# A change to a kernel

A Trainium2 kernel in raw Bass. Each change is traced through the code before it is run; then its result is given, and at the end why.

## The inputs

From the reference program:

~~~python
D_MODEL = 1024
BATCH = 1
SEQ = 256
DEPTH = 2
PLE_DIM = 256
R_HEADS = 4
R_DK = 64
R_DV = 128
R_CHUNK = 128
ROPE_BASE = 10000.0
M_HEADS = 4
M_DK = 64
M_DV = 128
M_CHUNK = 64
M_CONV = 4
AB_MIX = R_HEADS * R_DV + M_HEADS * M_DV
AB_SIZES = (R_HEADS * R_DK, R_HEADS * R_DK, R_HEADS * R_DV, R_HEADS * R_DV,
            M_HEADS * M_DK, M_HEADS * M_DK, M_HEADS * M_DV, M_HEADS * M_DV,
            M_HEADS, M_HEADS)
AB_COLS = sum(AB_SIZES)
N_HEADS = 16
N_KV_GROUPS = 2
HEAD_DIM = 64
CMP_BLOCK = 32
CMP_STRIDE = 16
CMP_HIDDEN = 256
SLC_BLOCK = 64
N_SELECT = 16
WINDOW = 512
Q_BLOCK = 128
NSA_SIZES = (N_HEADS * HEAD_DIM,) + (N_KV_GROUPS * HEAD_DIM,) * 6 + (N_HEADS * 3,)
NSA_COLS = sum(NSA_SIZES)
D_FF = 2816
FFN_CONV = 3
NEG = -1e30
BIG = 1e30
EPS = 1e-6
GRID_W = 64
CTX_LEN = 256
N_EVEN = (DEPTH + 1) // 2
N_ODD = DEPTH // 2
FOURIER_GROUPS = 4
FOURIER_GROUP_DIM = 128
FOURIER_WIDTH = FOURIER_GROUPS * FOURIER_GROUP_DIM
CONV_GROUPS = 4
CONV_WIDTH = 512
def setup_inputs(seed=0):
    out = dict(first_inputs(seed))
    for name, value in second_inputs(seed + 1).items():
        if name != "x":
            out[name + "_2"] = value
    return out
def setup_inputs(seed=0):
    import zlib
    import numpy as np
    out = dict(_drawn_inputs(seed))
    spreads = {}
    factors = {'ab_conv_b': 4.736,
     'ab_ret_norm_g': 5.344,
     'ab_ig_b': 8.0,
     'ab_m_norm_g': 5.768,
     'nsa_norm_g': 7.436,
     'nsa_q_norm_g': 8.0,
     'nsa_k_norm_g': 8.0,
     'nsa_cmp_pos_k': 8.0,
     'nsa_gate_b': 6.603,
     'ffn_norm_g': 2.882,
     'ffn_conv_b': 4.158,
     'ple_norm_g': 4.304,
     'ple_gate_norm_g': 8.0,
     'ctx_2': 13.323,
     'b_mod_2': 5.339,
     'norm_mix_g_2': 7.407,
     'norm_ffn_g_2': 36.559,
     'q_norm_g_2': 64.0,
     'k_norm_g_2': 64.0,
     'sink_logit_2': 8.0,
     'b_router_g_2': 57.612,
     'b_router_e_2': 64.0,
     'nsa_cmp_pos_v': 5.985,
     'c_ctx_2': 2.701}
    for name, (base, spread) in spreads.items():
        noise = np.random.default_rng([zlib.crc32(name.encode()), seed]).standard_normal(out[name].shape)
        drawn = base * np.exp(spread * noise) if base else spread * noise
        out[name] = __import__('jax').numpy.asarray(drawn.astype(out[name].dtype))
    for name, factor in factors.items():
        out[name] = (out[name] * factor).astype(out[name].dtype)
    return out
~~~

## The kernel

This version passes the check below. Parts that the changes do not touch are left out, as marked.

~~~python
from contextlib import ExitStack
import numpy as np
import concourse.bass as bass
from concourse import mybir
F32 = mybir.dt.float32
I32 = mybir.dt.int32
U32 = mybir.dt.uint32
ALU = mybir.AluOpType
ACT = mybir.ActivationFunctionType
AXX = mybir.AxisListType.X
P = 128
D = 1024
# ... lines 13 to 19 left out
NE = 32
# ... lines 21 to 23 left out
PAIRS = NE // 2
# ... lines 25 to 129 left out
def build_program(nc, a, out, table, PARAM_AT, stop=None):
    ctx = ExitStack()
    with ctx:
# ... lines 133 to 162 left out
        def upto(who, key):
            return table.get((who, key), 1)
        def wait(eng, who, key):
            eng.wait_ge(sems[who], upto(who, key))
# ... lines 167 to 285 left out
        LIST = sb("token_of_slot", PAIRS, I32)
# ... lines 287 to 291 left out
        def freed(eng, tile):
            wait(eng, "dve" if tile.startswith("mod") else "pe", tile + ".used")
# ... lines 294 to 298 left out
        class Tensor:
            def __init__(self, eng):
                self.eng = eng
                self.p = Progress("pe", sems["pe"], eng, table)
                self.banks = {}
            def take(self, b, who, key):
                if b in self.banks:
                    wait(self.eng, *self.banks[b])
                self.banks[b] = (who, key)
# ... lines 308 to 348 left out
        def norm_dve(dv, p, name, tiles, g, shift=None, scaled=()):
# ... lines 350 to 353 left out
        def norm_columns(dv, p, name, tiles, g, shift=None):
# ... lines 355 to 376 left out
        def rows(te, name, t, bank, reader, n=512, c0=0, src=None, tag=None, last=False, kc=KC, k0=0, within=(-1, None)):
# ... lines 378 to 1002 left out
        def nsa_pe(te):
# ... lines 1004 to 1098 left out
            for w in range(n + 2):
# ... lines 1100 to 1116 left out
                if w >= 2:
# ... lines 1118 to 1131 left out
                    for u in range(2):
                        wait(pe, ("dve", "act")[u], f"nsa.pt{v}{u}")
# ... lines 1134 to 1349 left out
        def em_pe(te):
# ... lines 1351 to 1355 left out
            def columns(nm, b0, who):
                w = te.weights(f"em.{nm}").rearrange("p (k n) -> p k n", k=8)
                for c in range(4):
                    te.take(b0 + c, who, f"em.{nm}{c}")
# ... lines 1360 to 1397 left out
        def residual(dv, p, tag, who, src, t, n, gate, key, buf):
# ... lines 1399 to 1454 left out
        def at_pe(te):
# ... lines 1456 to 1479 left out
            for w in range(n + 2):
# ... lines 1481 to 1495 left out
                if w >= 2:
# ... lines 1497 to 1509 left out
                    for u in range(2):
                        wait(pe, ("dve", "act")[u], f"at.pt{v}{u}")
# ... lines 1512 to 1682 left out
        class Experts:
# ... lines 1684 to 1749 left out
            def sp(self, sp, tiles):
                for n in range(6 * PAIRS):
                    self.load_weights(sp, n)
                for i, (name, parts) in enumerate(tiles[:4]):
                    sp.wait_ge(sems["pe"], upto("pe", self.done_with(6 * PAIRS - MSLOTS + i)))
                    load_tile(sp, name, parts)
                sp.wait_ge(sems["dve"], upto("dve", self.L + ".over"))
                sp.wait_ge(sems["pe"], upto("pe", f"{self.L}.out1.{PAIRS - 1}"))
# ... lines 1758 to 1771 left out
            def pe_turn(self, te, c):
                pe, p, L, b = te.eng, te.p, self.L, c % 2
                pe.wait_ge(self.rows_in[b], 16 * (c // 2) + 16 * b)
                if c >= 1:
                    pe.wait_ge(sems["act"], upto("act", f"{L}.xt0.{c - 1}"))
                    pe.wait_ge(sems["dve"], upto("dve", f"{L}.xt1.{c - 1}"))
                for hf in range(2):
                    for j in range(4):
                        m = pe.transpose(PS[:, hf, P * j:P * j + P], XG[:, b, 512 * hf + P * j:512 * hf + P * j + P], ident)
                    p.step(m, f"{L}.turn{hf}.{c}")
            def pe_first(self, te):
                pe, p, L, nt = te.eng, te.p, self.L, self.nt
                pe.wait_ge(sems["dve"], upto("dve", f"{L}.sel"))
                for hf in range(2):
                    for j in range(4):
                        for t in range(nt):
                            m = pe.matmul(PS[:, hf, P * j:P * j + P], XM[:, t, 512 * hf + P * j:512 * hf + P * j + P],
                                          self.SEL[:, t].rearrange("p h r -> p (h r)"), start=t == 0, stop=t == nt - 1)
                    p.step(m, f"{L}.turn{hf}.0")
            def pe_hidden(self, te, c, q):
                pe, p, L = te.eng, te.p, self.L
                self.loaded(pe, c, q)
                if q == 0:
                    pe.wait_ge(sems["act"], upto("act", f"{L}.xt0.{c}"))
                if c >= 1:
                    wait(pe, *(("act", f"{L}.silu.{c - 1}") if q == 0 else ("dve", f"{L}.prod.{c - 1}")))
                w = [self.slot(c, q, h).rearrange("p (k n) -> p k n", k=8) for h in range(2)]
                for k in range(KC):
                    if (q, k) == (0, 4):
                        pe.wait_ge(sems["dve"], upto("dve", f"{L}.xt1.{c}"))
                    for h in range(2):
                        m = pe.matmul(PS[64 * h:64 * h + 64, 2 + q, :], XT[c % 2][k // 4][:, k % 4, 64 * h:64 * h + 64], w[h][:, k, :],
                                      start=k == 0, stop=k == KC - 1)
                p.step(m, f"{L}.hid{2 * q + 1}.{c}")
            def pe_out(self, te, c):
                pe, p, L = te.eng, te.p, self.L
                pe.wait_ge(sems["dve"], upto("dve", f"{L}.prod.{c}"))
                for j in range(4):
                    m = pe.transpose(PS[:, 4, P * j:P * j + P], HP[:, j::4], ident)
                p.step(m, f"{L}.hidt.{c}")
                self.loaded(pe, c, 2)
                pe.wait_ge(sems["act"], upto("act", f"{L}.hgt.{c}"))
                w = [self.slot(c, 2, h).rearrange("p (j n) -> p j n", j=4) for h in range(2)]
                for n in range(2):
                    if c >= 1:
                        wait(pe, *(("act", f"{L}.yb0.{c - 1}"), ("dve", f"{L}.yb1.{c - 1}"))[n])
                    for j in range(4):
                        for h in range(2):
                            m = pe.matmul(PS[64 * h:64 * h + 64, 6 + n, :], HGT[:, j, 64 * h:64 * h + 64], w[h][:, j, 512 * n:512 * n + 512],
                                          start=j == 0, stop=j == 3)
                    p.step(m, f"{L}.out{n}.{c}")
            def pe(self, te):
                pe, p, L = te.eng, te.p, self.L
                def logits(t):
                    rows(te, f"{L}.r", t, 4 + t, ("dve", f"{L}.lg{t}"), n=36, last=t == self.nt - 1)
                def token_rows(t):
                    pe.wait_ge(sems["dve"], upto("dve", f"n.{L}.ht{t}"))
                    for hf in range(2):
                        b = 2 * (t % 2) + hf
                        te.take(b, "act", f"{L}.xm{t}{hf}")
                        for j in range(4):
                            m = pe.transpose(PS[:, b, P * j:P * j + P], HT[:, 4 * hf + j, P * t:P * t + P], ident)
                        p.step(m, f"{L}.xmt{t}{hf}")
                te.norm = f"n.{L}"
                logits(0)
                if self.nt == 4:
                    norm_pe(te, f"n.{L}", (2,))
                    logits(1)
                    norm_pe(te, f"n.{L}", (3,))
                    logits(2)
                    logits(3)
                    early = 0
                else:
                    token_rows(0)
                    norm_pe(te, f"n.{L}", (1,))
                    logits(1)
                    early = 1
                for t in range(early, self.nt):
                    token_rows(t)
                nt, b = self.nt, 4
                pe.wait_ge(sems["dve"], upto("dve", f"{L}.ct"))
                te.take(b, "dve", f"{L}.rk")
                ones, blocks = cst("ones")[:, 0:P], PS[:, b, 0:32 * (nt + 1)].rearrange("p (t e) -> p t e", e=NE)
                pe.matmul(blocks, cst("before"), self.CT, start=True, stop=False)
                for t in range(nt):
# ... lines 1857 to 1866 stand in the diff
                for t, k in choices:
                    for h in range(2):
                        m = pe.matmul(PS[64 * h:64 * h + 64, 5, 0:PAIRS], self.HR[:, t, k, :], self.OHT[:, t, k, h::2],
                                      start=(t, k) == choices[0], stop=(t, k) == choices[-1])
                p.step(m, f"{L}.lists")
# ... lines 1872 to 1880 stand in the diff
                n = pe.value_load(OVF[0:1, 16:17], min_val=0, max_val=15)
                with pe.If(n > 0):
                    pe.wait_ge(self.o_rows, 16)
                    with pe.Fori(0, n) as j:
                        pe.wait_ge(self.y, j + 1)
                        pe.wait_ge(self.selected, 3 * j + 3)
                        for t in range(self.nt):
                            for h in range(2):
                                m = pe.matmul(PS[64 * h:64 * h + 64, 0, :], self.OS[:, t, :], self.OXM[:, t, 512 * h:512 * h + 512],
                                              start=t == 0, stop=t == self.nt - 1)
                        m.then_inc(self.picked, 1)
                        pe.wait_ge(self.xa, j + 1)
                        for i in range(4):
                            m = pe.transpose(PS[:, 1, P * i:P * i + P], OXA[:, P * i:P * i + P], ident)
                        m.then_inc(self.t1, 1)
                        pe.wait_ge(self.o_loaded, 48 * j + 48)
                        pe.wait_ge(self.xt, j + 1)
                        w1, w3 = [self.o_slots[i].rearrange("p (k n) -> p k n", k=8) for i in range(2)]
                        for k in range(KC):
                            pe.matmul(PS[0:64, 2, :], OXT[:, k, :], w1[:, k, :], start=k == 0, stop=k == KC - 1)
                            m = pe.matmul(PS[64:128, 2, :], OXT[:, k, :], w3[:, k, :], start=k == 0, stop=k == KC - 1)
                        m.then_inc(self.m1, 1)
                        pe.wait_ge(self.h, j + 1)
                        for i in range(4):
                            m = pe.transpose(PS[:, 4, P * i:P * i + P], OH13[:, i::4], ident)
                        m.then_inc(self.t2, 1)
                        pe.wait_ge(self.g, j + 1)
                        w2 = self.o_slots[2].rearrange("p (j n) -> p j n", j=4)
                        for i in range(4):
                            pe.matmul(PS[0:64, 6, :], OHG[:, i, :], w2[:, i, 0:512], start=i == 0, stop=i == 3)
                            m = pe.matmul(PS[64:128, 6, :], OHG[:, i, :], w2[:, i, 512:1024], start=i == 0, stop=i == 3)
                        m.then_inc(self.m2, 1)
                with pe.Else():
                    pass
                pe.wait_ge(sems["act"], upto("act", f"{L}.stored"))
            def act_xt(self, ac, p, c):
                ac.wait_ge(sems["pe"], upto("pe", f"{self.L}.turn0.{c}"))
                p.step(ac.activation(XT[c % 2][0], PS[:, 0, :].rearrange("p (j r) -> p j r", j=4), ACT.Copy), f"{self.L}.xt0.{c}")
            def act(self, ac, p, after):
                L = self.L
                norm_act(ac, p, f"n.{L}", range(self.nt), after)
                for t in range(self.nt):
                    for hf in range(2):
                        ac.wait_ge(sems["pe"], upto("pe", f"{L}.xmt{t}{hf}"))
                        p.step(ac.activation(XM[:, t, 512 * hf:512 * hf + 512], PS[:, 2 * (t % 2) + hf, :], ACT.Copy), f"{L}.xm{t}{hf}")
                ac.wait_ge(sems["dve"], upto("dve", f"{L}.gsub"))
                p.step(ac.activation(self.G2, self.G2, ACT.Exp), f"{L}.gexp")
                ac.wait_ge(sems["dve"], upto("dve", f"{L}.d"))
                p.step(ac.activation(self.g0, self.g0, ACT.Exp), f"{L}.dexp")
                self.act_xt(ac, p, 0)
                for c in range(PAIRS):
                    ac.wait_ge(sems["pe"], upto("pe", f"{L}.hid1.{c}"))
# ... lines 1933 to 1939 stand in the diff
                    ac.wait_ge(sems["pe"], upto("pe", f"{L}.out0.{c}"))
                    if c >= 1:
                        ac.wait_ge(self.y_stored[0], 16 * c)
# ... lines 1943 to 1948 stand in the diff
                    ac.wait_ge(self.y_stored[b], 16 * PAIRS)
                ac.activation(SM[0:1, 831:832], cst("ones", 1)[:, 0:1], ACT.Copy).then_inc(self.y, 1)
                ac.wait_ge(sems["dve"], upto("dve", L + ".over"))
                n = ac.value_load(OVF[0:1, 16:17], min_val=0, max_val=15)
                with ac.If(n > 0):
                    with ac.Fori(0, n) as j:
                        ac.wait_ge(self.picked, j + 1)
                        ac.activation(OXA, PS[:, 0, :], ACT.Copy).then_inc(self.xa, 1)
                        ac.wait_ge(self.t1, j + 1)
                        ac.activation(OXT.rearrange("p (h j) r -> p j h r", h=2), PS[:, 1, :].rearrange("p (j h r) -> p j h r", j=4, h=2),
                                      ACT.Copy).then_inc(self.xt, 1)
                        ac.wait_ge(self.t2, j + 1)
                        ac.activation(OHS, PS[:, 4, :].rearrange("p (j r) -> p j r", j=4)[:, :, 0:64], ACT.Silu).then_inc(self.sl, 1)
                        ac.wait_ge(self.m2, j + 1)
                        ac.activation(OYB, PS[:, 6, :], ACT.Copy).then_inc(self.y, 1)
                        ac.wait_ge(self.y, j + 2)
                        row = CAP * NE + CAP * j
                        for hf in range(2):
                            ac.dma_start(yb_dram[bass.ds(row, CAP), 512 * hf:512 * hf + 512], OYB[64 * hf:64 * hf + 64, :]).then_inc(self.o_stored, 16)
                        ac.wait_ge(self.o_stored, 32 * j + 32)
                with ac.Else():
                    pass
                p.step(ac.activation(SM[0:1, 830:831], cst("ones", 1)[:, 0:1], ACT.Copy), f"{L}.stored")
                norm_table(ac, p)
                for t in range(self.nt + 1):
                    if t < self.nt:
                        ac.wait_ge(self.gathered[t][0], 16)
                        y0 = YG[:, t, 0, :]
                        p.step(ac.activation(y0, y0, ACT.Copy, scale=GWK[:, 2 * t:2 * t + 1]), f"{L}.y0{t}")
                    if t >= 1 and self.following:
                        ac.wait_ge(sems["dve"], upto("dve", f"{L}.x{t - 1}"))
                        if t >= 3:
                            ac.wait_ge(sems["pe"], upto("pe", f"{self.following}.tr{t - 3}1"))
                        norm_act_tile(ac, p, self.following, t - 1)
            def columns(self, dv, p, t):
                norm_columns(dv, p, f"n.{self.L}", (t,), lambda t: MODC[:, self.l, t // 2, 4, :], lambda t: MODC[:, self.l, t // 2, 3, :])
            def dve_xt(self, dv, p, c):
                dv.wait_ge(sems["pe"], upto("pe", f"{self.L}.turn1.{c}"))
                p.step(dv.tensor_copy(XT[c % 2][1], PS[:, 1, :].rearrange("p (j r) -> p j r", j=4)), f"{self.L}.xt1.{c}")
            def dve(self, dv, p):
                L, nt, l = self.L, self.nt, self.l
                def do(instr, *key):
                    p.step(instr, *key)
                    p.settle()
                def logits(t):
                    dv.wait_ge(sems["pe"], upto("pe", f"{L}.r.t{t}"))
                    p.step(dv.tensor_tensor(self.LG[:, t], PS[:, 4 + t, 0:36], prm(f"b_rt{l}"), ALU.add), f"{L}.lg{t}")
                if nt == 4:
                    self.columns(dv, p, 2)
                norm_scale(dv, p, f"n.{L}", nt - 1)
                self.columns(dv, p, nt - 1)
                dv.wait_ge(sems["pe"], upto("pe", f"n.{L}.tr{nt - 1}1"))
                p.step(dv.memset(self.CT[:, nt, :], 0.0))
                for t in range(nt):
                    logits(t)
                p.settle()
                iota = cst("iota")[:, 0:NE]
                bc = lambda v, n: v.unsqueeze(2).to_broadcast([P, v.shape[1], n])
                gl, el = self.LG[:, :, 0:4], self.LG[:, :, 4:36]
                i4 = iota[:, 0:4].unsqueeze(1).to_broadcast([P, nt, 4])
                do(dv.tensor_reduce(self.gm, gl, AXX, ALU.max))
                p.step(dv.tensor_tensor(self.G2, gl, bc(self.gm, 4), ALU.subtract), f"{L}.gsub")
                do(dv.tensor_tensor(self.GO, gl, bc(self.gm, 4), ALU.is_equal))
                do(dv.scalar_tensor_tensor(out=self.GO, in0=self.GO, scalar=-64.0, in1=i4, op0=ALU.mult, op1=ALU.add))
                do(dv.tensor_reduce(self.gm, self.GO, AXX, ALU.min))
                do(dv.tensor_tensor(self.GO, self.GO, bc(self.gm, 4), ALU.not_equal))
                e4 = el.rearrange("p t (g e) -> p t g e", g=4)
                for t in range(nt):
                    p.step(dv.scalar_tensor_tensor(out=e4[:, t], in0=self.GO[:, t].unsqueeze(2).to_broadcast([P, 4, 8]), scalar=NEG,
                                                   in1=e4[:, t], op0=ALU.mult, op1=ALU.add))
                p.settle()
                for t in range(nt):
                    p.step(dv.max(self.M8[:, t], el[:, t]))
                p.settle()
                for t in range(nt):
                    p.step(dv.max_index(EIDX[:, 8 * t:8 * t + 8], self.M8[:, t], el[:, t]))
                p.settle()
                p.step(dv.tensor_copy(self.IF, EIDX[:, 0:8 * nt].rearrange("p (t n) -> p t n", t=nt)))
                do(dv.tensor_tensor(self.g0.unsqueeze(2), self.M8[:, :, 1:2], self.M8[:, :, 0:1], ALU.subtract), f"{L}.d")
                do(dv.tensor_tensor(self.OH, self.IF[:, :, 0:2].unsqueeze(3).to_broadcast([P, nt, 2, NE]),
                                    iota.unsqueeze(1).unsqueeze(1).to_broadcast([P, nt, 2, NE]), ALU.is_equal))
                do(dv.tensor_tensor(self.CT[:, 0:nt, :], self.OH[:, :, 0, :], self.OH[:, :, 1, :], ALU.add), f"{L}.ct")
                four = lambda v, n: v.unsqueeze(3).to_broadcast([P, nt, 2, n])
                row_of = lambda v, n: v[:, 0:n].unsqueeze(1).unsqueeze(1).to_broadcast([P, nt, 2, n])
                per_choice = lambda table_: table_.to_broadcast([P, nt, 2, NE])
                p.step(dv.tensor_tensor(self.OHT, self.OH, cst("token")[:, 0:nt].unsqueeze(2).unsqueeze(3).to_broadcast([P, nt, 2, NE]), ALU.mult))
                dv.wait_ge(sems["pe"], upto("pe", f"{L}.rank"))
                rank = PS[:, 4, 0:32 * nt].rearrange("p (t e) -> p t e", t=nt)
                do(dv.scalar_tensor_tensor(out=self.FIRST, in0=rank[:, :, 0:2], scalar=1.0, in1=self.CT[:, 0:nt, 0:2], op0=ALU.add, op1=ALU.mult))
                p.step(dv.tensor_tensor(self.SEL, four(self.FIRST, CAP), cst("iota")[:, 1:CAP + 1].unsqueeze(1).unsqueeze(1).to_broadcast([P, nt, 2, CAP]),
                                        ALU.is_equal), f"{L}.sel")
                do(dv.tensor_tensor(self.TM, self.OH, per_choice(rank.unsqueeze(2)), ALU.mult))
                do(dv.tensor_reduce(self.rk, self.TM, AXX, ALU.add))
                p.step(dv.tensor_tensor(self.HR, four(self.rk, CAP), row_of(cst("iota"), CAP), ALU.is_equal), f"{L}.hot")
                p.step(dv.tensor_copy(self.CNT, PS[:, 4, 32 * nt:32 * nt + 32]), f"{L}.rk")
                self.dve_xt(dv, p, 0)
                dv.wait_ge(sems["pe"], upto("pe", f"{L}.lists"))
                do(dv.tensor_scalar(LIST[:, 0:PAIRS], PS[:, 5, 0:PAIRS], float(NO_TOKEN), None, ALU.add), f"{L}.list")
                dv.wait_ge(sems["act"], upto("act", f"{L}.gexp"))
                do(dv.tensor_reduce(self.gv, self.G2, AXX, ALU.add))
                do(dv.reciprocal(self.gv, self.gv))
                dv.wait_ge(sems["act"], upto("act", f"{L}.dexp"))
                do(dv.tensor_scalar(self.tmp, self.g0, 1.0, None, ALU.add))
                do(dv.reciprocal(self.tmp, self.tmp))
                do(dv.tensor_tensor(self.tmp, self.tmp, self.gv, ALU.mult))
                do(dv.tensor_copy(self.GW[:, :, 0:1], self.tmp.unsqueeze(2)))
                do(dv.tensor_tensor(self.GW[:, :, 1:2], self.tmp.unsqueeze(2), self.g0.unsqueeze(2), ALU.mult))
                BIG = 1.5 * 2 ** 23
                c_if = self.IF[:, :, 0:2]
                p.step(dv.tensor_scalar(self.EX, self.CNT, -1.0 - (CAP - 1) / 2, 1.0 / CAP, ALU.add, ALU.mult))
                do(dv.tensor_scalar(self.qq, self.rk, -(CAP - 1) / 2, 1.0 / CAP, ALU.add, ALU.mult))
                p.step(dv.tensor_scalar(self.EX, self.EX, BIG, None, ALU.add))
                do(dv.tensor_scalar(self.qq, self.qq, BIG, None, ALU.add))
                p.step(dv.tensor_scalar(self.EX, self.EX, -BIG, 0.0, ALU.add, ALU.max))
                do(dv.tensor_scalar(self.qq, self.qq, -BIG, None, ALU.add))
                do(dv.tensor_tensor_scan(self.END, cst("ones")[:, 0:32], self.EX, 0.0, ALU.mult, ALU.add))
                do(dv.tensor_tensor(self.STA, self.END, self.EX, ALU.subtract))
                p.step(dv.tensor_tensor(self.TM, self.OH, per_choice(self.STA.unsqueeze(1).unsqueeze(1)), ALU.mult))
                p.step(dv.scalar_tensor_tensor(out=self.rk, in0=self.qq, scalar=-float(CAP), in1=self.rk, op0=ALU.mult, op1=ALU.add))
                p.step(dv.scalar_tensor_tensor(out=self.sl_, in0=self.qq, scalar=float(NE - 1), in1=c_if, op0=ALU.add, op1=ALU.subtract))
                do(dv.tensor_scalar(self.ov, self.qq, 1.0, None, ALU.min))
                do(dv.tensor_reduce(self.st, self.TM, AXX, ALU.add))
                do(dv.tensor_tensor(self.st, self.st, self.sl_, ALU.add))
                do(dv.tensor_tensor(self.st, self.st, self.ov, ALU.mult))
                do(dv.tensor_tensor(self.st, self.st, c_if, ALU.add))
                do(dv.scalar_tensor_tensor(out=self.rb, in0=self.st, scalar=float(CAP), in1=self.rk, op0=ALU.mult, op1=ALU.add))
                do(dv.tensor_copy(ROWS[:, 0:2 * nt].rearrange("p (t k) -> p t k", t=nt), self.rb), f"{L}.rows")
                dv.tensor_scalar(self.rb, self.rb, -float(CAP * NE), None, ALU.add).then_inc(self.selected, 1)
                do(dv.tensor_copy(self.EO[:, 16:17], self.END[0:1, 31:32]))
                do(dv.tensor_copy(GWK[:, 0:2 * nt].rearrange("p (t k) -> p t k", t=nt), self.GW))
                do(dv.tensor_tensor(self.EC, self.END[0:1].unsqueeze(1).to_broadcast([1, 16, 32]),
                                    iota[0:1, 0:16].unsqueeze(2).to_broadcast([1, 16, 32]), ALU.is_le))
                do(dv.tensor_reduce(self.EO[:, 0:16], self.EC, AXX, ALU.add))
                do(dv.tensor_scalar(self.EO[:, 0:16], self.EO[:, 0:16], float(NE - 1), None, ALU.min))
                do(dv.tensor_copy(OVF[0:1, 0:17], self.EO[:, 0:17]), L + ".over")
                for c in range(PAIRS):
# ... lines 2085 to 2096 stand in the diff
                        dv.wait_ge(self.selected, 3 * j + 1)
                        dv.tensor_tensor(self.ohit, four(self.rb, CAP), row_of(cst("iota"), CAP), ALU.is_equal).then_inc(self.selected, 1)
                        dv.wait_ge(self.selected, 3 * j + 2)
                        dv.tensor_tensor(self.OS, self.ohit[:, :, 0, :], self.ohit[:, :, 1, :], ALU.add).then_inc(self.selected, 1)
                        dv.tensor_scalar(self.rb, self.rb, -float(CAP), None, ALU.add).then_inc(self.selected, 1)
                        dv.wait_ge(self.m1, j + 1)
                        dv.tensor_copy(OH13, PS[:, 2, :]).then_inc(self.h, 1)
                        dv.wait_ge(self.sl, j + 1)
                        dv.tensor_tensor(OHG, OHS, PS[:, 4, :].rearrange("p (j r) -> p j r", j=4)[:, :, 64:128], ALU.mult).then_inc(self.g, 1)
                with dv.Else():
                    pass
                dv.wait_ge(gate_loaded[1 + 2 * l], 32)
                for t in range(nt + 1):
                    if t < nt:
                        y0, y1 = YG[:, t, 0, :], YG[:, t, 1, :]
                        dv.wait_ge(self.gathered[t][1], 16)
                        dv.wait_ge(sems["act"], upto("act", f"{L}.y0{t}"))
                        do(dv.scalar_tensor_tensor(out=y0, in0=y1, scalar=GWK[:, 2 * t + 1:2 * t + 2], in1=y0, op0=ALU.mult, op1=ALU.add))
                        do(dv.tensor_tensor(y0, y0, GB[:, t // 2, :], ALU.mult))
                        p.step(dv.tensor_tensor(X[:, t, :], X[:, t, :], y0, ALU.add), f"{L}.x{t}", *([L + ".end"] if t == nt - 1 else []))
                    if t >= 1 and self.following:
                        norm_scale(dv, p, self.following, t - 1)
            def pool(self, po):
                L = self.L
                for t in range(self.nt):
                    po.wait_ge(sems["act"], upto("act", f"{L}.xm{t}0"))
                    po.wait_ge(sems["act"], upto("act", f"{L}.xm{t}1"))
                    po.dma_start(xm_dram[P * t:P * t + P, :], XM[:, t, :]).then_inc(self.xm_written, 16)
                po.wait_ge(sems["dve"], upto("dve", f"{L}.list"))
                po.wait_ge(self.xm_written, 16 * self.nt)
                for c in range(1, PAIRS):
                    po.wait_ge(sems["pe"], upto("pe", f"{L}.turn1.{max(c - 2, 0)}"))
                    po.indirect_dma_start(XG[:, c % 2, :], None, xm_dram[:, :], bass.IndirectOffsetOnAxis(ap=LIST[:, c:c + 1], axis=0),
                                          bounds_check=4 * P - 1, oob_is_err=False).then_inc(self.rows_in[c % 2], 16)
                po.wait_ge(sems["dve"], upto("dve", f"{L}.rows"))
                if self.l == 0:
                    po.wait_ge(zeroed, 16 * 4)
                po.wait_ge(sems["act"], upto("act", f"{L}.stored"))
                for t in range(self.nt):
                    for k in range(2):
                        po.indirect_dma_start(YG[:, t, k, :], None, yb_dram[:, :],
                                              bass.IndirectOffsetOnAxis(ap=ROWS[:, 2 * t + k:2 * t + k + 1], axis=0))\
                            .then_inc(self.gathered[t][k], 16)
        moe = [Experts(0, 4, "em.res13", "n.mix1" if on("at") else None), Experts(1, 2, "at.res11", None)] if on("moe0") else None
        def moe_zero_fill(po):
            po.memset(ZERO, 0.0).then_inc(zero_set, 1)
            po.wait_ge(zero_set, 1)
            pieces = [yb_dram[NE * CAP + 256 * q:][0:256] for q in range(4)]
            for q, rows_ in enumerate(pieces):
                po.wait_ge(sems["pe"], upto("pe", f"nsa.s{2 * q}0"))
                po.dma_start(rows_.rearrange("(p n) (h c) -> p (n h) c", p=P, h=16), ZERO.unsqueeze(1).to_broadcast([P, 32, 64]))\
                    .then_inc(zeroed, 16)
        def gate_rows(po, j, layer, v):
            for r in range(2):
                po.dma_start(GB[:, r, :], mod_dram[layer, r:r + 1, D * v:D * v + D].to_broadcast([P, D])).then_inc(gate_loaded[j], 16)
        @block.sync
        def _(sp):
            sp.dma_start(X[:, 0:2, :], a["x"].rearrange("o (t p) d -> p (o t) d", p=P)).then_inc(x_loaded, 16)
            sp.dma_start(CST[:, 0:P + 1], a["consts"][:, 0:P + 1]).then_inc(ident_loaded, 16)
            sp.dma_start(PRM[:, :], a["params"]).then_inc(params_loaded, 16)
            for i_, (name, parts) in enumerate(stream[:moe_at[0]]):
                load_tile(sp, name, parts)
                if i_ == 1:
                    sp.dma_start(CST[:, P + 1:], a["consts"][:, P + 1:]).then_inc(consts_loaded, 16)
                if i_ == 8:
                    sp.dma_start(X[:, 2:4, :], a["ctx_2"].rearrange("o (t p) d -> p (o t) d", p=P)).then_inc(ctx_loaded, 16)
            if on("moe0"):
                moe[0].sp(sp, stream[moe_at[0]:moe_at[1]])
            if on("out"):
                moe[1].sp(sp, [])
            for t in range(2):
                sp.wait_ge(sems["dve"], upto("dve", f"moe1.x{t}" if on("out") else "end"))
                sp.dma_start(out[0, P * t:P * t + P, :], X[:, t, :]).then_inc(out_sem, 16)
            sp.wait_ge(out_sem, 32)
        @block.gpsimd
        def _(po):
            p = Progress("pool", sems["pool"], po, table)
            for i in range(2):
                po.dma_start(GB[:, i, :], a["ple_norm_g"][i:i + 1, :].to_broadcast([P, D])).then_inc(emb_sem[i], 16)
            if on("mod"):
# ... lines 2177 to 2295 left out
~~~

## The check

Each version is built for the chip and then run in the instruction-level simulator with its race detector on. The run must end, and the outputs must be finite and agree with the reference within bounds. A version can fail by a data race, a semaphore race, a deadlock, NaN or inf, wrong values, a read of memory that it has not written, or a refusal by the build. The simulator fills memory that was never written with NaN and refuses most reads of bytes that still belong to an earlier tile.

## Change 1, to the kernel above

~~~diff
--- before.py
+++ after.py
@@ -1857,10 +1857,10 @@
                     m = pe.matmul(blocks[:, t + 1:nt + 1, :], ones, self.CT[:, t:t + 1, :].to_broadcast([P, nt - t, NE]),
                                   start=False, stop=t == nt - 1)
                 p.step(m, f"{L}.rank")
-                for who in te.banks.values():
-                    wait(pe, *who)
+                for b in range(4):
+                    wait(pe, *te.banks[b])
+                self.pe_first(te)
                 te.banks = {}
-                self.pe_first(te)
                 pe.wait_ge(sems["dve"], upto("dve", f"{L}.hot"))
                 te.take(5, "dve", f"{L}.list")
                 choices = [(t, k) for t in range(self.nt) for k in range(2)]
@@ -1872,9 +1872,12 @@
                 for c in range(PAIRS):
                     self.pe_hidden(te, c, 0)
                     self.pe_hidden(te, c, 1)
-                    if c + 1 < PAIRS:
+                    late = self.nt == 2 and c == 0
+                    if c + 1 < PAIRS and not late:
                         self.pe_turn(te, c + 1)
                     self.pe_out(te, c)
+                    if late:
+                        self.pe_turn(te, 1)
                 pe.wait_ge(sems["dve"], upto("dve", L + ".over"))
                 pe.wait_ge(sems["act"], upto("act", f"{L}.yb0.{PAIRS - 1}"))
                 pe.wait_ge(sems["dve"], upto("dve", f"{L}.yb1.{PAIRS - 1}"))
@@ -1933,7 +1936,8 @@
                     if c >= 1:
                         ac.wait_ge(sems["dve"], upto("dve", f"{L}.prod.{c - 1}"))
                     p.step(ac.activation(HS, PS[:, 2, :], ACT.Silu), f"{L}.silu.{c}")
-                    if c + 1 < PAIRS:
+                    late = self.nt == 2 and c == 0
+                    if c + 1 < PAIRS and not late:
                         self.act_xt(ac, p, c + 1)
                     ac.wait_ge(sems["pe"], upto("pe", f"{L}.hidt.{c}"))
                     p.step(ac.activation(HGT, PS[:, 4, :].rearrange("p (j r) -> p j r", j=4), ACT.Copy), f"{L}.hgt.{c}")
@@ -1943,6 +1947,8 @@
                     p.step(ac.activation(YB[:, 0, :], PS[:, 6, :], ACT.Copy), f"{L}.yb0.{c}")
                     p.settle()
                     ac.dma_start(yb_dram[P * c:P * c + P, 0:512], YB[:, 0, :]).then_inc(self.y_stored[0], 16)
+                    if late:
+                        self.act_xt(ac, p, 1)
                     ac.wait_ge(sems["dve"], upto("dve", f"{L}.yb1.{c}"))
                     ac.dma_start(yb_dram[P * c:P * c + P, 512:1024], YB[:, 1, :]).then_inc(self.y_stored[1], 16)
                 for b in range(2):
@@ -2085,12 +2091,15 @@
                     dv.wait_ge(sems["pe"], upto("pe", f"{L}.hid3.{c}"))
                     dv.wait_ge(sems["act"], upto("act", f"{L}.silu.{c}"))
                     p.step(dv.tensor_tensor(HP, HS, PS[:, 3, :], ALU.mult), f"{L}.prod.{c}")
-                    if c + 1 < PAIRS:
+                    late = self.nt == 2 and c == 0
+                    if c + 1 < PAIRS and not late:
                         self.dve_xt(dv, p, c + 1)
                     dv.wait_ge(sems["pe"], upto("pe", f"{L}.out1.{c}"))
                     if c >= 1:
                         dv.wait_ge(self.y_stored[1], 16 * c)
                     p.step(dv.tensor_copy(YB[:, 1, :], PS[:, 7, :]), f"{L}.yb1.{c}")
+                    if late:
+                        self.dve_xt(dv, p, 1)
                 n = dv.value_load(OVF[0:1, 16:17], min_val=0, max_val=15)
                 with dv.If(n > 0):
                     with dv.Fori(0, n) as j:
~~~

### Trace

1. The diff, hunk by hunk.
 - Hunk 1, `pe`: before `pe_first`, the wait over every entry of `te.banks` becomes a wait on entries 0 to 3. `te.banks = {}` moves after `pe_first`. Touches PSUM banks 0 to 7 and the name `b`.
 - Hunk 2, `pe` loop: for `nt == 2`, c = 0, `pe_turn(te, 1)` moves from before `pe_out(te, 0)` to after it. Banks 0, 1, 4, 6, 7; `XG[:, 1]`; `rows_in[1]`.
 - Hunks 3 and 4, `act`: in the same case `act_xt(1)` moves after the first half-store of `YB`. Bank 0, `XT[1][0]`.
 - Hunk 5, `dve`: in the same case `dve_xt(1)` moves after `yb1.0`. Bank 1, `XT[1][1]`.

2. Do entries 0 to 3 exist, and what do they name? `token_rows(t)` runs `b = 2 * (t % 2) + hf` and `te.take(b, "act", f"{L}.xm{t}{hf}")`. With nt = 4 the last takes are t = 2 for banks 0, 1 and t = 3 for banks 2, 3. With nt = 2 they include t = 0 for banks 0, 1 and t = 1 for banks 2, 3. All four keys exist, and `te.banks[3]` is the last `xm` of the phase on ACT (`xm31` or `xm11`). If the unprinted `norm_pe` between `token_rows(0)` and `token_rows(1)` retakes bank 0 or 1, the entry still exists. The loop leaves `b` at 3. `blocks` was already sliced with b = 4, and no later line of `pe` uses `b`. `pe_first` does not call `take`, so the moved clearing changes nothing inside it.

3. Does `pe_first` still have its inputs? It reads `XM` and `self.SEL`. `XM` is written by ACT in program order up to the last `xm`, waited through `te.banks[3]`. The Trainium skill states that ScalarE and VectorE queues are strict FIFO, so the last count covers the earlier writes. `SEL` is covered by its own `pe.wait_ge(sems["dve"], upto("dve", f"{L}.sel"))`. Its outputs are banks 0 and 1, whose readers are among the waited entries.

4. Which waits were lost? Entries for banks 4 to 7: bank 4 has `("dve", L.rk)`; bank 5 has at least the logits reader `lg1`; banks 6 and 7 hold `lg2`, `lg3`, or older readers when nt = 2. An older ACT reader precedes the last `xm` on ACT, which is waited. An older DVE reader precedes `sel` on DVE, which `pe_first` waits. Only `rk` is later than `sel`: DVE goes `sel`, TM, `rk` reduce, `hot`, then `tensor_copy(self.CNT, PS[:, 4, ...])` as `L.rk`.

5. Can PE write bank 4 while DVE still reads rank or count there? After `pe_first` (banks 0, 1) PE writes bank 5 (`lists`), banks 2 and 3 (`pe_hidden`), then bank 4 in `pe_out(te, 0)`. That last is preceded by `pe.wait_ge(sems["dve"], upto("dve", f"{L}.prod.{c}"))`, and `prod.0` follows `rk` on DVE. No PE write meets the bank 4 read, so the Trainium skill's PSUM collision rule is not violated.

6. Does `lists` overwrite bank 5 early, since `take(5, ...)` now finds an empty dictionary? It found an empty dictionary before as well. The explicit `hot` wait ahead of it lies after every logits read on DVE; `HR` and `OHT` are written by then. Bank 5 is safe. Banks 6 and 7 for c = 0 come after the `prod.0` and `hgt.0` waits, later still than every earlier reader.

7. Could the earlier start expose a shared buffer? ACT may now write `XT[0][0]` while DVE is between `sel` and `rk`. The layout is left out. DVE there uses OH, TM, rk, HR, CNT, `iota` and the rank bank. OH, TM, rk, CNT and `iota` are used again by DVE after `rk`, when `act_xt(0)` was already free to run; HR is read by PE in `lists`, also after `pe_first`. So an overlap with `XT[0][0]` would already have been unordered in the passing version. SEL was read by `pe_first` after all these DVE writes in the old order, so none of them can overlay SEL either.

8. Does the shortened wait make a cycle? DVE reaches `dve_xt(0)` after `rk` and waits `turn1.0`. PE reaches `turn1.0` needing only `sel` and ACT's `xm`. ACT's `dexp` needs `d`, earlier on DVE. No edge returns.

9. Layer 1, first trip. PE: hidden(0,0), hidden(0,1), out(0), turn(1), then hidden(1,0). ACT: silu.0, hgt.0, yb0.0, store half 0, xt0.1, wait yb1.0, store half 1. DVE: prod.0, yb1.0, xt1.1. PE `out(0)` needs prod.0 and hgt.0; neither engine has a turn wait in front of them now. ACT `yb0.0` needs out0.0, DVE `yb1.0` needs out1.0, both before the turn on PE. PE `turn(1)` needs xt0.0, xt1.0 and `rows_in[1]` ≥ 16*0 + 16 = 16. ACT then needs `turn0.1`, DVE `turn1.1`, and hidden(1,0) needs xt0.1, silu.0 and, at k = 4, xt1.1. Every awaited item stands ahead of its waiter. All three engines carry the same `late` condition, so a mismatch that would hang does not occur.

10. Does the pool's gather depend on the moved turn? Gathers c = 1 and c = 2 wait `turn1.0`; c = 3 waits `turn1.1`, c = 4 waits `turn1.2`. So `rows_in[1]` receives 16 from c = 1, and its next 16 only after `turn1.1`, which has read `XG[:, 1]`. The wait for 16 can only be met by gather 1, and `XG[:, 1]` is not overwritten early. Gather 2 goes to `XG[:, 0]` and waits `turn1.0`, which `pe_first` signals at its end.

11. The second trip and the last. At c = 1, `late` is false: PE runs hidden(1,*), turn(2), out(1); ACT runs silu.1 then xt0.2; DVE runs prod.1 then xt1.2. `turn(2)` waits xt0.1 and xt1.1, so banks 0 and 1 are free. `XT[0]` is rewritten after turn 2, behind hidden(0)'s reads; the Trainium skill says MATMULs complete in program order. At c = 15 no turn is issued in either form. Layer 0 with nt = 4 never takes the late path.

12. Other reused buffers around trip 0. `HP`: prod.1 waits hid3.1, later on PE than hidt.0. `HS`: silu.1 waits prod.0. `HGT`: hgt.1 waits hidt.1, behind out1.0. `YB[:, 0]`: yb0.1 waits `y_stored[0]` ≥ 16. `YB[:, 1]`: yb1.1 waits `y_stored[1]` ≥ 16; ACT issues that store after xt0.1, which waits only on turn 1, itself independent of yb1.1. `XT[1]` before c = 1 was last read before this layer's expert phase, long finished.

13. Do moved keys keep valid counts? Waits go through `upto(who, key)`, keyed by name, and every key is still issued once per layer. The body of `Progress` and the filling of `table` are left out; no printed line uses a fixed count for these keys. Weight slots wait through the unprinted `done_with`; `out1.0` only moves earlier relative to turn 1, and out(0)'s weights do not need turn 1. Operands and shapes are unchanged, so nothing new meets an operand rule.

14. Weighing. The riskiest new access is `pe_first` and what follows running while DVE still reads bank 4 for `hot` and `rk`. The `prod.0` wait ahead of the first new write to bank 4 closes it. The moved turn is consistent on PE, ACT, DVE and pool. No fault was found; the forecast is a pass, with residual doubt in the unseen slot bookkeeping.

Verdict before the run: it passes the check (chance of passing: 92 in 100).

### Result

The version passed the check. It also gave the right result on a Trainium2 chip.

## Why change 1 passed

A near version deadlocked:

~~~text
DeadlockException: Deadlock detected!
simulate(): machine quiescent with 45 timeline(s) still parked — deadlock:
  core 0 I-10254: parked on SemWait { wait: SyncWait { sync_type: semaphore, id: 101, ant_name: Some("act_done"), wait_mode: sem_ge_imm, wait_value: Some(497), wait_reg: None }, receive_overhead_ns: 29 }
  core 0 I-2222: parked on SemWait { wait: SyncWait { sync_type: semaphore, id: 100, ant_name: Some("pe_done"), wait_mode: sem_ge_imm, wait_value: Some(590), wait_reg: None }, receive_overhead_ns: 8 }
[cut]
~~~

From that version to this one:

~~~diff
--- before.py
+++ after.py
@@ -1937,5 +1937,6 @@
                         ac.wait_ge(sems["dve"], upto("dve", f"{L}.prod.{c - 1}"))
                     p.step(ac.activation(HS, PS[:, 2, :], ACT.Silu), f"{L}.silu.{c}")
-                    if c + 1 < PAIRS:
+                    late = self.nt == 2 and c == 0
+                    if c + 1 < PAIRS and not late:
                         self.act_xt(ac, p, c + 1)
                     ac.wait_ge(sems["pe"], upto("pe", f"{L}.hidt.{c}"))
@@ -1947,4 +1948,6 @@
                     p.settle()
                     ac.dma_start(yb_dram[P * c:P * c + P, 0:512], YB[:, 0, :]).then_inc(self.y_stored[0], 16)
+                    if late:
+                        self.act_xt(ac, p, 1)
                     ac.wait_ge(sems["dve"], upto("dve", f"{L}.yb1.{c}"))
                     ac.dma_start(yb_dram[P * c:P * c + P, 512:1024], YB[:, 1, :]).then_inc(self.y_stored[1], 16)
@@ -2089,5 +2092,6 @@
                     dv.wait_ge(sems["act"], upto("act", f"{L}.silu.{c}"))
                     p.step(dv.tensor_tensor(HP, HS, PS[:, 3, :], ALU.mult), f"{L}.prod.{c}")
-                    if c + 1 < PAIRS:
+                    late = self.nt == 2 and c == 0
+                    if c + 1 < PAIRS and not late:
                         self.dve_xt(dv, p, c + 1)
                     dv.wait_ge(sems["pe"], upto("pe", f"{L}.out1.{c}"))
@@ -2095,4 +2099,6 @@
                         dv.wait_ge(self.y_stored[1], 16 * c)
                     p.step(dv.tensor_copy(YB[:, 1, :], PS[:, 7, :]), f"{L}.yb1.{c}")
+                    if late:
+                        self.dve_xt(dv, p, 1)
                 n = dv.value_load(OVF[0:1, 16:17], min_val=0, max_val=15)
                 with dv.If(n > 0):
~~~

The easiest place to break was the moved turn of layer 1's first pair. PE now issues `self.pe_turn(te, 1)` only after `self.pe_out(te, 0)`. Inside `pe_out`, PE waits for `hgt.0` on ACT, and `pe_turn(1)` is what produces `turn0.1` and `turn1.1`. ACT must therefore reach `hgt.0` without waiting for `turn0.1`. The lines that ensure this are `if c + 1 < PAIRS and not late:` before `self.act_xt(ac, p, c + 1)`, and `if late: self.act_xt(ac, p, 1)` after `yb0.0`. DVE moves `dve_xt(1)` behind `yb1.0` in the same way.

The near version lacks exactly these ACT and DVE edits, so the diff shown does not touch PE. There ACT stands in `act_xt(1)` at `turn0.1` ahead of `hgt.0`, while PE stands in `pe_out(0)` at `hgt.0` ahead of that turn. The message shows this shape: one timeline parked on `act_done` at 497, another on `pe_done` at 590. Those may be `hgt.0` and `turn0.1`; the message names neither the keys nor the engines. DVE's early `turn1.1` wait would also hold back `yb1.0`. The rule comes from the code: no engine's wait may stand ahead of a step that the awaited step itself needs.

The trace in hindsight. The forecast was right. Step 9 decided it: it walks PE, ACT and DVE through layer 1's first trip and finds that no turn wait stands ahead of `hgt.0`, `yb0.0` or `yb1.0`. Step 7 says "DVE there uses OH, TM, rk, HR, CNT"; it omits CT and FIRST, but CT is last read before the instruction that signals `sel` and FIRST is last read by it, so the words hold for the stretch named. Steps 2 to 6 close the shortened bank wait through the four waited `xm` entries, `sel`, `hot` and `prod.0`. Steps 7 and 13 left the buffer layout, `Progress` and the slot bookkeeping to unprinted lines; the pass, in simulator and on chip, settles those doubts for the runs made.

To carry over. When one engine's step is moved behind another step that waits on a second engine, check that the second engine's wait for the moved step has also moved behind what the first engine now needs, under the same condition and on every consuming engine.
